# A change to a kernel

A Trainium2 kernel in raw Bass. Each change is traced through the code before it is run; then its result is given, and at the end why.

## The inputs

From the reference program:

~~~python
D_MODEL = 1024
BATCH = 1
SEQ = 512
DEPTH = 2
CHUNK = 64
RMS_EPS = 1e-6
SSM_GROUP = 16
SSM_WIDTH = D_MODEL // 4
SSM_GROUPS = SSM_WIDTH // SSM_GROUP
SSM_STATE = 64
GMLP_HEADS = 4
GMLP_HEAD_DIM = 64
GMLP_WIDTH = GMLP_HEADS * GMLP_HEAD_DIM
GMLP_BLOCK = 128
ATT_HEADS = 8
ATT_HEAD_DIM = 64
ATT_WIDTH = ATT_HEADS * ATT_HEAD_DIM
KV_RANK = 128
IDX_HEADS = 4
IDX_DIM = 64
TOPK_MAX = 256
Q_BLOCK = 128
MIX_WIDTH = SSM_WIDTH + GMLP_WIDTH + ATT_WIDTH
IN_SIZES = (SSM_WIDTH, GMLP_WIDTH, GMLP_WIDTH, ATT_WIDTH, KV_RANK, IDX_HEADS * IDX_DIM, IDX_DIM, IDX_HEADS)
IN_WIDTH = sum(IN_SIZES)
IN_SPLITS = [sum(IN_SIZES[:i + 1]) for i in range(len(IN_SIZES) - 1)]
PEER_HEADS = 8
PEER_KEY_DIM = 128
PEER_N_KEYS = 128
PEER_N_EXPERTS = PEER_N_KEYS * PEER_N_KEYS
PEER_TOPK = 16
PEER_TOKEN_BLOCK = 128
kernel_name = "hybrid_s5_gmlp_dsa_peer_adaln"
~~~

The reference program's inputs, by name, type and shape:

~~~text
x: float32 [1, 512, 1024]
c: float32 [1, 1024]
norm1_g: float32 [2, 1024]
norm2_g: float32 [2, 1024]
w_mod: float32 [2, 1024, 6144]
b_mod: float32 [2, 6144]
w_in: float32 [2, 1024, 1732]
ssm_a_re_log: float32 [2, 16, 64]
ssm_a_im: float32 [2, 16, 64]
ssm_b_re: float32 [2, 16, 64, 16]
ssm_b_im: float32 [2, 16, 64, 16]
ssm_c_re: float32 [2, 16, 16, 64]
ssm_c_im: float32 [2, 16, 16, 64]
ssm_d: float32 [2, 256]
ssm_log_dt: float32 [2, 16]
ssm_w_glu: float32 [2, 256, 256]
ssm_b_glu: float32 [2, 256]
gmlp_w_sp: float32 [2, 4, 128, 128]
gmlp_b_sp: float32 [2, 4, 128]
kv_norm_g: float32 [2, 128]
w_uk: float32 [2, 8, 64, 128]
w_uv: float32 [2, 8, 128, 64]
w_out: float32 [2, 1024, 1024]
peer_w_q: float32 [2, 1024, 1024]
peer_k1: float32 [2, 128, 64]
peer_k2: float32 [2, 128, 64]
peer_u: float32 [2, 16384, 1024]
peer_v: float32 [2, 16384, 1024]
final_g: float32 [1024]
~~~

## The kernel

This version passes the check below. Parts that the changes do not touch are left out, as marked.

~~~python
import math
from contextlib import ExitStack
import concourse.bass as bass
from concourse import mybir
F32 = mybir.dt.float32
I32 = mybir.dt.int32
U32 = mybir.dt.uint32
ALU = mybir.AluOpType
ACT = mybir.ActivationFunctionType
AXX = mybir.AxisListType.X
D = 1024
T = 128
SEQ = 512
NB = SEQ // T
DEPTH = 2
KT = D // 128
EPS = 1e-6
IN_W = 1732
AH, AHD, RANK = 8, 64, 128
IH = 4
TOPK = 128
PH, PK, NKEY = 8, 16, 128
HK = PH * PK
NEXP = NKEY * NKEY
NR = 8
GB = 4
NBAT = HK // GB
AHEAD = NR // GB
NEG = -1e30
GONE = -3e38
GELU_A, GELU_S = 0.044715, math.sqrt(2.0 / math.pi)
C_V, C_Q, C_CKV, C_QI, C_KI, C_WI = 512, 768, 1280, 1408, 1664, 1728
GROUPS = [(0, 512), (512, 512), (1024, 512), (1536, IN_W - 1536)]
SHIFT1, SCALE1, GATE1, SHIFT2, SCALE2, GATE2 = range(6)
NAMES = """x_in ss1 h_ready hT_ps hT_sb proj_ps proj_sb ki_cached bu_ps bu_used prods y_ps glu_in glu_th
yg_ready z_ps z_th vn_ready ckvn_ready g_ps mix_ready ckvT_ps ckv_cached sc_ps relu_sb qa_ps qa_sb
lg_ps lg_used nmax exp_done p_ready pt_ps pt_sb o_ps o_sb yc_ps yc_sb out_ps x1_ready ss2 h2_ready
h2T_ps h2T_sb pq_ps pq_sb s_ps top_ready gexp routed chain act_pre act_th w_ready diag_ready dots
mixed xn_ready x_stored x1_loaded x1_saved cc_exp crep_ready e_ready e_ps mod_ps mod_added params c_loaded w_l0 w_l1
gain_in state_re debug""".split()
def build(nc, A, out, debug=None):
    ctx = ExitStack()
    with ctx:
        def sb(name, cols, dt=F32, rows=128):
            return ctx.enter_context(nc.sbuf_tensor(name, [rows, cols], dt))
        def ps(name, cols):
            return ctx.enter_context(nc.psum_tensor(name, [128, cols], F32))
# ... lines 48 to 78 left out
        py = ps("py", D)
        pj = [ps("pj0", 512), ps("pj1", 512)]
        pw = ps("pw", 4 * 512)
        x_mid = nc.dram_tensor("x_mid", [SEQ, D], F32, kind="Internal").ap()
        x_mix = nc.dram_tensor("x_mix", [SEQ, D], F32, kind="Internal").ap()
        ux = A["peer_u"].rearrange("l e d -> (l e) d")
        vx = A["peer_v"].rearrange("l e d -> (l e) d")
        def col(i, n=1):
            return cols[:, i:i + n]
        SS1, RS1, SS2, RS2, B128, LIMP, PCOL, HALF, ODD = range(9)
        V5, R5, MU, DEN, NM, RD, WSC, DSK, BGH, CACT, EVEN = 9, 14, 19, 23, 31, 39, 47, 51, 53, 55, 63
        S = {n: ctx.enter_context(nc.semaphore(n)) for n in NAMES}
        nums = sorted(s.num for s in S.values())
        assert nums == list(range(nums[0], nums[0] + len(nums)))
        arrive = ctx.enter_context(nc.semaphore("arrive"))
        go = {e: ctx.enter_context(nc.semaphore("go_" + e)) for e in ("pool", "act", "pe", "dve")}
        landU = [ctx.enter_context(nc.semaphore(f"landU{i}")) for i in range(NR)]
        landV = [ctx.enter_context(nc.semaphore(f"landV{i}")) for i in range(NR)]
        consts = ctx.enter_context(nc.semaphore("consts"))
        LAND = 16 * HK // NR
        NPAR = 35
        def meet(eng, name):
            eng.drain().then_inc(arrive, 1)
            eng.wait_ge(go[name], 1)
            eng.sem_inc(go[name], -1)
        def legs(eng, leg):
            if debug:
                leg(0, 0, True, None, 0)
                if debug == "two":
                    leg(0, 1, True, None, 0)
                return
            leg(0, 0, True, None, 0)
            with eng.Fori(1, NB) as b:
                leg(0, b, True, (0, b - 1), (b - 1) * LAND)
            leg(1, 0, True, (0, NB - 1), (NB - 1) * LAND)
            with eng.Fori(1, NB) as b:
                leg(1, b, True, (1, b - 1), (b + (NB - 1)) * LAND)
            leg(1, 0, False, (1, NB - 1), (2 * NB - 1) * LAND)
        block = ctx.enter_context(nc.Block())
        def is_first(b):
            return isinstance(b, int) and b == 0
# ... lines 120 to 133 left out
                def rows(ring, land, src, j, freed, idx):
                    for k in range(j * GB, (j + 1) * GB):
                        if k >= NR and g is not None:
                            pool.wait_ge(freed, k - NR + 1)
                        pool.indirect_dma_start(
                            out=ring[k % NR][:, :], out_offset=None, in_=src,
                            in_offset=bass.IndirectOffsetOnAxis(ap=idx[:, k % HK:k % HK + 1], axis=0),
                        ).then_inc(land[k % NR], 16)
# ... lines 142 to 156 left out
        def _(a):
            def leg(l, b, mixers, g, before):
                done = [0]
                def gathered(n):
                    if g is None:
                        return
                    while done[0] < n:
                        j = done[0]
                        if j < NBAT:
                            a.wait_ge(S["act_pre"], j + 1)
                            a.activation(atmp[:, (j % 2) * GB:(j % 2 + 1) * GB], atmp[:, (j % 2) * GB:(j % 2 + 1) * GB],
                                         ACT.Tanh, scale=GELU_S).then_inc(S["act_th"], 1)
                        if j >= 1:
                            a.wait_ge(S["w_ready"], j)
                            for k in range((j - 1) * GB, j * GB):
                                if k >= GB:
                                    a.wait_ge(S["mixed"], k - GB + 1)
                                a.activation(diag[:, (k % GB) * 128:(k % GB + 1) * 128], ident[:, :], ACT.Copy,
                                             scale=wbat[:, k % (2 * GB):k % (2 * GB) + 1]).then_inc(S["diag_ready"], 1)
                        done[0] += 1
                def copy(dst, src, sem):
                    a.activation(dst, src, ACT.Copy).then_inc(S[sem], 1)
                if mixers:
# ... lines 180 to 184 left out
                        gathered(2)
                        a.wait_ge(S["mod_added"], 24)
                    a.activation(hh[:, :], xs[:, :], ACT.Square, accum_out=col(SS1)).then_inc(S["ss1"], 1)
                    gathered(3)
                    for n in range(2):
                        a.wait_ge(S["hT_ps"], n + 1)
                        copy(hT[:, n * 512:(n + 1) * 512], pj[n][:, :], "hT_sb")
                    for n in range(4):
                        a.wait_ge(S["proj_ps"], n + 1)
                        wide = 512 if n < 3 else 260
                        copy(pr[:, n * 512:n * 512 + wide], pj[n % 2][:, 0:wide], "proj_sb")
                        if n < 3:
                            gathered(4 + n)
                    copy(kiT_all[:, bass.ds(b * T, T)], pj[1][:, 128:256], "ki_cached")
                    gathered(8)
                    a.wait_ge(S["ckvT_ps"], 1)
                    copy(ckvT_all[:, bass.ds(b * T, T)], pj[1][:, 256:384], "ckv_cached")
                    copy(ckv_all[:, bass.ds(b * T, T)], wk[:, 1664:1792], "ckv_cached")
                    a.wait_ge(S["glu_in"], 1)
                    a.activation(wk[:, 256:512], wk[:, 256:512], ACT.Tanh, scale=GELU_S).then_inc(S["glu_th"], 1)
                    gathered(9)
                    a.wait_ge(S["z_ps"], 1)
                    for j in range(2):
                        a.activation(wk[:, 512 + j * 128:640 + j * 128], pj[0][:, 256 + j * 128:384 + j * 128], ACT.Tanh,
# ... lines 209 to 214 left out
                        a.wait_ge(S["qa_ps"], n + 1)
                        a.activation(hh[:, n * 512:(n + 1) * 512], pj[n][:, :], ACT.Copy,
                                     scale=AHD ** -0.5).then_inc(S["qa_sb"], 1)
                    gathered(16)
                    def evac_p(h):
                        a.wait_ge(S["pt_ps"], h + 1)
                        if h >= 2:
                            a.wait_ge(S["o_ps"], h - 1)
                        copy(hT[:, (h % 2) * 512:(h % 2 + 1) * 512], pj[h % 2][:, :], "pt_sb")
                        if h in (3, 7):
                            a.wait_ge(S["o_ps"], h + 1)
                            if h == 3:
                                a.wait_ge(S["mix_ready"], 2)
                            copy(pr[:, (h // 4) * 512:(h // 4 + 1) * 512], pw[:, 1024:1536], "o_sb")
                    for h in range(AH):
# ... lines 230 to 233 left out
                                     ACT.Exp, bias=col(NM + h), accum_out=col(DEN + h)).then_inc(S["exp_done"], 1)
                        if h >= 1:
                            evac_p(h - 1)
                        gathered(16 + h // 2)
                    evac_p(AH - 1)
                    a.wait_ge(S["yc_ps"], 1)
                    copy(mixT[:, 512:1024], pw[:, 1536:2048], "yc_sb")
                    gathered(20)
                    a.wait_ge(S["x1_ready"], 2)
                    gathered(21)
                    a.activation(wk[:, 1024:2048], xs[:, :], ACT.Square, accum_out=col(SS2)).then_inc(S["ss2"], 1)
                    gathered(23)
                    for n in range(2):
                        a.wait_ge(S["h2T_ps"], n + 1)
                        copy(hT[:, n * 512:(n + 1) * 512], pj[n][:, :], "h2T_sb")
                    for n in range(2):
                        a.wait_ge(S["pq_ps"], n + 1)
                        copy(pr[:, n * 512:(n + 1) * 512], pj[n][:, :], "pq_sb")
                        if n == 0:
                            gathered(24)
                    gathered(29)
                    a.wait_ge(S["top_ready"], 1)
                    a.activation(gate_w[:, :], gate_w[:, :], ACT.Exp).then_inc(S["gexp"], 1)
                gathered(NBAT + 1)
# ... lines 258 to 260 left out
        def _(t):
            t.wait_ge(consts, 9)
            def leg(l, b, mixers, g, before):
                done = [0]
                def gathered(n):
                    if g is None:
                        return
                    while done[0] < n:
                        j = done[0]
                        if j >= 1:
                            for k in range((j - 1) * GB, j * GB):
                                t.wait_ge(S["diag_ready"], k + 1)
                                t.wait_ge(landV[k % NR], before + 16 * (k // NR + 1))
                                for c in range(2):
                                    mm = t.matmul(py[:, c * 512:(c + 1) * 512], diag[:, (k % GB) * 128:(k % GB + 1) * 128],
                                                  ringV[k % NR][:, c * 512:(c + 1) * 512], start=k == 0, stop=k == HK - 1)
                                mm.then_inc(S["mixed"], 1)
                        done[0] += 1
                def turn(dst, src, last=None):
                    m = t.transpose(dst, src, ident[:, :])
                    if last:
                        m.then_inc(S[last], 1)
                wn = [0]
                def weights():
                    n = wn[0]
                    wn[0] += 1
                    t.wait_ge(S[f"w_l{n % 2}"], 16 * (n // 2 + 1))
                    return wring[n % 2]
                if mixers:
# ... lines 290 to 315 left out
                    def across(dst, wt, gc, c0, width, last=None):
                        for k in range(KT):
                            mm = t.matmul(dst, wt[:, k * gc + c0:k * gc + c0 + width], hT[:, k * 128:(k + 1) * 128],
                                          start=k == 0, stop=k == KT - 1)
                        return mm
                    def along(dst, wt, gc, c0, width):
                        for k in range(KT):
                            mm = t.matmul(dst, hT[:, k * 128:(k + 1) * 128], wt[:, k * gc + c0:k * gc + c0 + width],
                                          start=k == 0, stop=k == KT - 1)
                        return mm
                    wt = weights()
                    for f in range(4):
                        mm = across(pj[0][:, f * 128:(f + 1) * 128], wt, 512, f * 128, 128)
                    mm.then_inc(S["proj_ps"], 1)
                    gathered(3)
                    wt = weights()
                    along(pj[1][:, 0:256], wt, 512, 0, 256)
                    for f in range(2):
# ... lines 334 to 340 left out
                                              BB[32 * q:32 * q + 32, j * 128:(j + 1) * 128],
                                              pr[32 * q:32 * q + 32, j * 128:(j + 1) * 128], start=True, stop=True)
                    mm.then_inc(S["bu_ps"], 1)
                    gathered(4)
                    wt = weights()
                    for f in range(2):
                        across(pj[0][:, f * 128:(f + 1) * 128], wt, 512, f * 128, 128)
                    along(pj[0][:, 256:384], wt, 512, 256, 128)
                    across(pj[0][:, 384:512], wt, 512, 384, 128).then_inc(S["proj_ps"], 1)
                    gathered(5)
                    wt = weights()
                    gc = GROUPS[3][1]
                    t.wait_ge(S["proj_sb"], 2)
                    across(pj[1][:, 0:128], wt, gc, 0, 128)
                    across(pj[1][0:64, 128:256], wt, gc, 128, 64)
                    across(pj[1][64:128, 128:256], wt, gc, 128, 64)
                    along(pj[1][:, 256:260], wt, gc, 192, 4).then_inc(S["proj_ps"], 1)
                    gathered(6)
                    t.wait_ge(S["prods"], 1)
                    t.wait_ge(S["proj_sb"], 3)
                    for j in range(2):
# ... lines 362 to 365 left out
                            for i, (C, at) in enumerate(((CCre, 0), (nCre, 2048), (nCim, 1024), (nCim, 3072))):
                                mm = t.matmul(dst, C[:, cs], wk[:, at + m * 128:at + (m + 1) * 128], start=i == 0, stop=i == 3)
                    mm.then_inc(S["y_ps"], 1)
                    gathered(7)
                    t.wait_ge(S["vn_ready"], 1)
                    t.wait_ge(S["ki_cached"], 1)
                    for h in range(4):
# ... lines 373 to 376 left out
                    t.wait_ge(S["ckvn_ready"], 1)
                    t.wait_ge(S["mix_ready"], 1)
                    turn(pj[1][:, 256:384], wk[:, 1664:1792], "ckvT_ps")
                    gathered(8)
                    t.wait_ge(S["yg_ready"], 1)
                    for jo in range(2):
                        for ji in range(2):
# ... lines 384 to 398 left out
                            mm = t.matmul(pj[n][:, i * 128:(i + 1) * 128], wuk[64 * n:64 * n + 64, i * 128:(i + 1) * 128],
                                          pr[64 * n:64 * n + 64, at:at + 128], start=True, stop=True)
                        mm.then_inc(S["qa_ps"], 1)
                    gathered(15)
                    t.wait_ge(S["relu_sb"], 4)
                    t.wait_ge(S["qa_sb"], 2)
                    def logits(h):
                        if h >= 2:
                            t.wait_ge(S["lg_used"], h - 1)
                        q = hh[:, (h % 2) * 512 + (h // 2) * 128:(h % 2) * 512 + (h // 2 + 1) * 128]
                        t.matmul(pw[:, (h % 2) * 512:(h % 2 + 1) * 512], q, ckvT_all[:, :],
                                 start=True, stop=True).then_inc(S["lg_ps"], 1)
                    def values(h):
                        t.wait_ge(S["p_ready"], h + 1)
                        if h >= 2:
                            t.wait_ge(S["pt_sb"], h - 1)
                        for s in range(4):
                            turn(pj[h % 2][:, s * 128:(s + 1) * 128], wk[:, 3072 + (h % 2) * 512 + s * 128:3200 + (h % 2) * 512 + s * 128],
                                 "pt_ps" if s == 3 else None)
                        t.wait_ge(S["pt_sb"], h + 1)
                        if h == 4:
                            t.wait_ge(S["o_sb"], 1)
                        for s in range(4):
                            mm = t.matmul(pw[:, 1024 + (h % 4) * 128:1152 + (h % 4) * 128], ckv_all[:, s * 128:(s + 1) * 128],
                                          hT[:, (h % 2) * 512 + s * 128:(h % 2) * 512 + (s + 1) * 128], start=s == 0, stop=s == 3)
                        mm.then_inc(S["o_ps"], 1)
                    for h in range(AH):
                        logits(h)
                        if h >= 1:
                            values(h - 1)
                        gathered(15 + h // 2)
                    values(AH - 1)
                    t.wait_ge(S["o_sb"], 2)
                    for h in range(AH):
                        mm = t.matmul(pw[64 * (h % 2):64 * (h % 2) + 64, 1536 + (h // 2) * 128:1664 + (h // 2) * 128],
                                      wuv[:, h * 64:(h + 1) * 64], pr[:, h * 128:(h + 1) * 128], start=True, stop=True)
                    mm.then_inc(S["yc_ps"], 1)
                    gathered(19)
                    t.wait_ge(S["yc_sb"], 1)
                    for n in range(2):
                        wt = weights()
                        for k in range(KT):
                            mm = t.matmul(pj[n][:, :], mixT[:, k * 128:(k + 1) * 128], wt[:, k * 512:(k + 1) * 512],
                                          start=k == 0, stop=k == KT - 1)
                        mm.then_inc(S["out_ps"], 1)
                    gathered(22)
                    t.wait_ge(S["h2_ready"], 1)
                    for k in range(KT):
                        turn(pj[k // 4][:, (k % 4) * 128:(k % 4 + 1) * 128], hh[:, k * 128:(k + 1) * 128],
                             "h2T_ps" if k % 4 == 3 else None)
                    t.wait_ge(S["h2T_sb"], 2)
                    for n in range(2):
                        wt = weights()
                        for f in range(4):
                            mm = across(pj[n][:, f * 128:(f + 1) * 128], wt, 512, f * 128, 128)
                        mm.then_inc(S["pq_ps"], 1)
                        if n == 0:
                            gathered(23)
                    t.wait_ge(S["pq_sb"], 2)
                    for half in range(2):
                        for f in range(PH):
                            mm = t.matmul(pw[:, (half * 8 + f) * 128:(half * 8 + f + 1) * 128], pr[64 * half:64 * half + 64, f * 128:(f + 1) * 128],
                                          kT[64 * half:64 * half + 64, :], start=True, stop=True)
                    mm.then_inc(S["s_ps"], 1)
                    gathered(28)
                gathered(NBAT + 1)
                meet(t, "pe")
            legs(t, leg)
        @block.vector
        def _(v):
# ... lines 469 to 479 left out
            def leg(l, b, mixers, g, before):
                done, chained = [0], [0]
                def link(ins):
                    chained[0] += 1
                    ins.then_inc(S["chain"], 1)
                    v.wait_ge(S["chain"], chained[0])
                def note(ins):
                    chained[0] += 1
                    ins.then_inc(S["chain"], 1)
                def settled():
                    v.wait_ge(S["chain"], chained[0])
                def weigh(j):
                    v.wait_ge(S["act_th"], j + 1)
                    s = slice((j % 2) * GB, (j % 2 + 1) * GB)
                    link(v.scalar_tensor_tensor(wbat[:, s], atmp[:, s], 1.0, abat[:, s], ALU.add, ALU.mult))
                    v.tensor_tensor(wbat[:, s], wbat[:, s], gate_g[:, j * GB:(j + 1) * GB], ALU.mult).then_inc(S["w_ready"], 1)
                def gathered(n):
                    if g is None:
                        return
                    while done[0] < n:
                        j = done[0]
                        if j < NBAT:
                            s = slice((j % 2) * GB, (j % 2 + 1) * GB)
                            for k in range(j * GB, (j + 1) * GB):
                                v.wait_ge(landU[k % NR], before + 16 * (k // NR + 1))
                                c = k % (2 * GB)
                                v.tensor_tensor_reduce(out=ringU[k % NR][:, :], in0=ringU[k % NR][:, :], in1=h2g[:, :],
                                                       scale=1.0, scalar=0.0, op0=ALU.mult, op1=ALU.add,
                                                       accum_out=abat[:, c:c + 1]).then_inc(S["dots"], 1)
                            v.wait_ge(S["dots"], (j + 1) * GB)
                            link(v.tensor_tensor(atmp[:, s], abat[:, s], abat[:, s], ALU.mult))
                            link(v.tensor_scalar(atmp[:, s], atmp[:, s], GELU_A, 1.0, ALU.mult, ALU.add))
                            v.tensor_tensor(atmp[:, s], atmp[:, s], abat[:, s], ALU.mult).then_inc(S["act_pre"], 1)
                        if j >= 1:
                            if j >= 3:
                                v.wait_ge(S["diag_ready"], (j - 2) * GB)
                            weigh(j - 1)
                        done[0] += 1
                def rsqrt(dst, src, bits):
                    tmp = bits.bitcast(F32)
                    link(v.tensor_scalar(bits, src.bitcast(I32), 1, None, ALU.logical_shift_right))
                    link(v.tensor_scalar(dst.bitcast(I32), bits, -1.0, float(0x5f3759df), ALU.mult, ALU.add))
                    for _ in range(3):
                        link(v.tensor_tensor(tmp, dst, dst, ALU.mult))
                        link(v.tensor_tensor(tmp, tmp, src, ALU.mult))
                        link(v.tensor_scalar(tmp, tmp, -0.5, 1.5, ALU.mult, ALU.add))
                        link(v.tensor_tensor(dst, dst, tmp, ALU.mult))
                def sm8(i):
                    return sm[:, i * 8:(i + 1) * 8]
# ... lines 529 to 629 left out
                    def by8(x):
                        return x.unsqueeze(2).broadcast_to([128, 8, 16])
                    def v3(x):
                        return x.rearrange("p (m h) -> p m h", m=8)
# ... lines 634 to 681 left out
                def mod(i, c0=0, n=D):
                    return modb[:, i * D + c0:i * D + c0 + n]
                def normed(ss, rs, scale, shift, ready):
                    link(v.tensor_scalar(col(ss), col(ss), 1.0 / D, EPS, ALU.mult, ALU.add))
                    rsqrt(col(rs), col(ss), it[:, 2:3])
                    link(v.scalar_tensor_tensor(hh[:, :], xs[:, :], col(rs), mod(scale), ALU.mult, ALU.mult))
                    v.tensor_tensor(hh[:, :], hh[:, :], mod(shift), ALU.add).then_inc(S[ready], 1)
                def mixer():
# ... lines 690 to 694 left out
                    gathered(1)
                    v.wait_ge(S["ss1"], 1)
                    normed(SS1, RS1, SCALE1, SHIFT1, "h_ready")
                    gathered(5)
                    v.wait_ge(S["bu_ps"], 1)
                    pq = pw[:, :].rearrange("p (q r x) -> p q r x", q=4, r=2)
                    bre, bim = pq[:, :, 0, :], pq[:, :, 1, :]
                    def q4(x):
                        return x.rearrange("p (q x) -> p q x", q=4)
                    t1, t2, t3, t4 = (wk[:, i * D:(i + 1) * D] for i in range(4))
                    cosq, sinq = q4(cosT[:, :]), q4(sinT[:, :])
# ... lines 706 to 710 left out
                    note(v.tensor_tensor(t1, t1, t2, ALU.add))
                    v.wait_ge(S["bu_used"], 1)
                    link(v.tensor_tensor(t3, t3, t4, ALU.subtract))
                    gathered(6)
                    for m in range(8):
                        ms = slice(m * 128, (m + 1) * 128)
                        mg = m8[:, m:m + 1].broadcast_to([128, 128])
                        note(v.tensor_tensor_scan(t2[:, ms], mg, t1[:, ms], state[:, m:m + 1], ALU.mult, ALU.add))
                        note(v.tensor_tensor_scan(t4[:, ms], mg, t3[:, ms], state[:, 8 + m:9 + m], ALU.mult, ALU.add))
                    settled()
                    gathered(7)
                    note(v.tensor_tensor(t1, t2, cosT[:, :], ALU.mult))
                    note(v.tensor_tensor(t3, t4, sinT[:, :], ALU.mult))
                    settled()
                    note(v.tensor_tensor(t2, t2, sinT[:, :], ALU.mult))
                    link(v.tensor_tensor(t4, t4, cosT[:, :], ALU.mult))
                    def last(x):
                        return x.rearrange("p (m t) -> p m t", m=8)[:, :, T - 1]
# ... lines 729 to 733 left out
                    def h4(x):
                        return x.rearrange("p (h d) -> p h d", h=4)
                    def bc4(x):
                        return x.unsqueeze(2).broadcast_to([128, 4, 64])
# ... lines 738 to 747 left out
                    rsqrt(col(R5, 5), col(V5, 5), it[:, 3:8])
                    v.tensor_tensor(h4(vc), h4(vc), bc4(col(R5, 4)), ALU.mult).then_inc(S["vn_ready"], 1)
                    v.scalar_tensor_tensor(wk[:, 1664:1792], ckv, col(R5 + 4), kvg[:, :], ALU.mult, ALU.mult).then_inc(S["ckvn_ready"], 1)
                    gathered(8)
                    v.wait_ge(S["g_ps"], 1)
                    v.tensor_tensor(mixT[:, 256:512], pj[1][:, 0:256], pr[:, 256:512], ALU.mult).then_inc(S["mix_ready"], 1)
                    y, yt = wk[:, 0:256], wk[:, 256:512]
# ... lines 755 to 761 left out
                    v.wait_ge(S["glu_th"], 1)
                    link(v.scalar_tensor_tensor(y, yt, 1.0, y, ALU.add, ALU.mult))
                    v.tensor_scalar(y, y, 0.5, None, ALU.mult).then_inc(S["yg_ready"], 1)
                    gathered(9)
                    v.wait_ge(S["z_th"], 2)
                    link(v.scalar_tensor_tensor(yt, wk[:, 512:768], 1.0, y, ALU.add, ALU.mult))
                    v.tensor_scalar(mixT[:, 0:256], yt, 0.5, None, ALU.mult).then_inc(S["mix_ready"], 1)
# ... lines 769 to 779 left out
                        link(v.scalar_tensor_tensor(sc, wk[:, 2048 + h * 512:2560 + h * 512], col(WSC + h), sc, ALU.mult, ALU.add))
                    link(v.tensor_tensor(sc, sc, am, ALU.add))
                    link(v.tensor_tensor(nd, am, nd, ALU.add))
                    gathered(10)
                    for r in range(TOPK // 8):
                        link(v.max(val[:, 0:8], sc))
                        link(v.match_replace(sc, val[:, 0:8], sc, GONE))
                        gathered(10 + (r + 1) * 6 // 16)
                    link(v.tensor_scalar(D_, sc, -2e38, NEG, ALU.is_gt, ALU.mult))
                    link(v.tensor_tensor(D_, D_, nd, ALU.add))
                    def scale_p(h):
                        v.wait_ge(S["exp_done"], h + 1)
                        link(v.reciprocal(col(RD + h), col(DEN + h)))
                        P = wk[:, 3072 + (h % 2) * 512:3584 + (h % 2) * 512]
                        v.tensor_scalar(P, P, col(RD + h), None, ALU.mult).then_inc(S["p_ready"], 1)
                    for h in range(AH):
# ... lines 796 to 798 left out
                        L = wk[:, 2048 + (h % 2) * 512:2560 + (h % 2) * 512]
# ... lines 800 to 802 left out
                        v.tensor_reduce(col(NM + h), L, AXX, ALU.max, negate=True).then_inc(S["nmax"], 1)
                        if h >= 1:
                            scale_p(h - 1)
                        gathered(16 + h // 2)
                    scale_p(AH - 1)
                    gathered(20)
                    for n in range(2):
                        v.wait_ge(S["out_ps"], n + 1)
                        ns = slice(n * 512, (n + 1) * 512)
                        link(v.tensor_tensor(wk[:, ns], pj[n][:, :], mod(GATE1, n * 512, 512), ALU.mult))
                        v.tensor_tensor(xs[:, ns], xs[:, ns], wk[:, ns], ALU.add).then_inc(S["x1_ready"], 1)
                    v.wait_ge(S["x1_ready"], 2)
                    gathered(21)
                    v.wait_ge(S["ss2"], 1)
                    normed(SS2, RS2, SCALE2, SHIFT2, "h2_ready")
                    gathered(24)
                    v.wait_ge(S["s_ps"], 1)
                    s16 = pw[:, :].rearrange("p (f n) -> p f n", f=16)
                    r16 = wk[:, 2048:4096].rearrange("p (f n) -> p f n", f=16)
# ... lines 822 to 826 left out
                    for f in range(16):
                        note(v.max_index(i16[:, f, 0:8], v16[:, f, 0:8], s16[:, f, :]))
                        note(v.match_replace(r16[:, f, :], v16[:, f, 0:8], s16[:, f, :], GONE))
                        if f % 8 == 7:
                            gathered(25 + f // 8)
                    settled()
                    for f in range(16):
                        note(v.max(v16[:, f, 8:16], r16[:, f, :]))
                    settled()
                    for f in range(16):
                        note(v.max_index(i16[:, f, 8:16], v16[:, f, 8:16], r16[:, f, :]))
                    settled()
                    gathered(27)
                    cand = wk[:, 0:2048].rearrange("p (h a b) -> p h a b", h=8, a=16)
                    va = val[:, 0:128].unsqueeze(2).broadcast_to([128, 128, 16]).rearrange("p (h a) b -> p h a b", h=8)
                    vb2 = val[:, 128:256].rearrange("p (h b) -> p h b", h=8).unsqueeze(2).broadcast_to([128, 8, 16, 16])
# ... lines 843 to 853 left out
                        note(v.max_index(cp8[:, h, 0:8], cv8[:, h, 0:8], c8[:, h, :]))
                        note(v.match_replace(d8[:, h, :], cv8[:, h, 0:8], c8[:, h, :], GONE))
                    settled()
                    gathered(28)
                    for h in range(PH):
                        note(v.max(cv8[:, h, 8:16], d8[:, h, :]))
                    settled()
                    for h in range(PH):
                        note(v.max_index(cp8[:, h, 8:16], cv8[:, h, 8:16], d8[:, h, :]))
                    settled()
                    gathered(29)
                    gw8 = gate_w[:, :].rearrange("p (h k) -> p h k", h=8)
                    v.tensor_tensor(gw8, cv8, cv8[:, :, 0:1].broadcast_to([128, 8, 16]), ALU.subtract).then_inc(S["top_ready"], 1)
                    pa, pb = hT[:, 768:896].bitcast(I32), hT[:, 896:1024].bitcast(I32)
# ... lines 868 to 879 left out
                    for src, half, dst in ((af, 0, e1), (bf, 1, e2)):
                        link(v.tensor_tensor(eq, src.unsqueeze(2).broadcast_to([128, 128, 16]),
                                             iota16[:, :].unsqueeze(1).broadcast_to([128, 128, 16]), ALU.is_equal))
                        keys = ixf[:, half * 128:(half + 1) * 128].rearrange("p (h a) -> p h a", h=8)
                        link(v.tensor_tensor(eq4, eq4, keys.unsqueeze(2).broadcast_to([128, 8, 16, 16]), ALU.mult))
                        link(v.tensor_reduce(dst, eq, AXX, ALU.add))
                        gathered(30)
                    link(v.tensor_scalar(e1, e1, float(NKEY), float(l * NEXP), ALU.mult, ALU.add))
                    link(v.tensor_tensor(e1, e1, e2, ALU.add))
                    link(v.tensor_copy(idx_w[:, :], e1))
# ... lines 890 to 924 left out
            def bcast(row, n=128):
                return row.partition_broadcast(n)
# ... lines 927 to 930 left out
                def weights(src, c0, width):
                    n = wn[0]
                    wn[0] += 1
                    if n >= 2:
                        sem, count = users[n - 2]
                        sp.wait_ge(S[sem], count)
                    sp.dma_start(wring[n % 2][:, 0:KT * width].rearrange("p (k c) -> p k c", k=KT),
                                 src.rearrange("(k p) c -> p k c", p=128)[:, :, c0:c0 + width]).then_inc(S[f"w_l{n % 2}"], 16)
                def par(dst, src):
                    sp.dma_start(dst, src, allow_slow_non_contiguous=True).then_inc(S["params"], 16)
                    npar[0] += 1
# ... lines 942 to 1015 left out
_INS = ["x", "c", "norm1_g", "norm2_g", "w_mod", "b_mod", "w_in", "ssm_a_re_log", "ssm_a_im", "ssm_b_re",
# ... lines 1017 to 1019 left out
DEBUG = None
def kernel(**inputs):
# ... lines 1022 to 1026 left out
    for name in _INS:
        a = np.ascontiguousarray(inputs[name])
        arrays[f"in_{name}"] = a
        A[name] = nc.dram_tensor(f"in_{name}", a.shape, mybir.dt.from_np(a.dtype), kind="ExternalInput").ap()
    out = nc.dram_tensor("out", (1, SEQ, D), F32, kind="ExternalOutput").ap()
# ... lines 1032 to 1035 left out
~~~

## The check

Each version is built for the chip and then run in the instruction-level simulator with its race detector on. The run must end, and the outputs must be finite and agree with the reference within bounds. A version can fail by a data race, a semaphore race, a deadlock, NaN or inf, wrong values, a read of memory that it has not written, or a refusal by the build. The simulator fills memory that was never written with NaN and refuses most reads of bytes that still belong to an earlier tile.

## Change 1, to the kernel above

~~~diff
--- before.py
+++ after.py
@@ -32,6 +32,15 @@
 C_V, C_Q, C_CKV, C_QI, C_KI, C_WI = 512, 768, 1280, 1408, 1664, 1728
 GROUPS = [(0, 512), (512, 512), (1024, 512), (1536, IN_W - 1536)]
 SHIFT1, SCALE1, GATE1, SHIFT2, SCALE2, GATE2 = range(6)
+PACE = {
+    "start": [3], "projected": [4, 5, 6, 7], "states": [8], "gated": [9],
+    "picked": [10 + (r + 1) * 6 // 16 for r in range(16)],
+    "heads": [16 + (3 * h + 1) // 4 for h in range(8)],
+    "values": [22], "x1": [23], "h2": [25], "queries": [25],
+    "routing": [26, 27, 28, 28, 29, 30],
+}
+def upto(stage, i=0):
+    return PACE[stage][i]
 NAMES = """x_in ss1 h_ready hT_ps hT_sb proj_ps proj_sb ki_cached bu_ps bu_used prods y_ps glu_in glu_th
 yg_ready z_ps z_th vn_ready ckvn_ready g_ps mix_ready ckvT_ps ckv_cached sc_ps relu_sb qa_ps qa_sb
 lg_ps lg_used nmax exp_done p_ready pt_ps pt_sb o_ps o_sb yc_ps yc_sb out_ps x1_ready ss2 h2_ready
@@ -185,7 +194,7 @@
                         gathered(2)
                         a.wait_ge(S["mod_added"], 24)
                     a.activation(hh[:, :], xs[:, :], ACT.Square, accum_out=col(SS1)).then_inc(S["ss1"], 1)
-                    gathered(3)
+                    gathered(upto("start"))
                     for n in range(2):
                         a.wait_ge(S["hT_ps"], n + 1)
                         copy(hT[:, n * 512:(n + 1) * 512], pj[n][:, :], "hT_sb")
@@ -194,15 +203,15 @@
                         wide = 512 if n < 3 else 260
                         copy(pr[:, n * 512:n * 512 + wide], pj[n % 2][:, 0:wide], "proj_sb")
                         if n < 3:
-                            gathered(4 + n)
+                            gathered(upto("projected", n))
                     copy(kiT_all[:, bass.ds(b * T, T)], pj[1][:, 128:256], "ki_cached")
-                    gathered(8)
+                    gathered(upto("states"))
                     a.wait_ge(S["ckvT_ps"], 1)
                     copy(ckvT_all[:, bass.ds(b * T, T)], pj[1][:, 256:384], "ckv_cached")
                     copy(ckv_all[:, bass.ds(b * T, T)], wk[:, 1664:1792], "ckv_cached")
                     a.wait_ge(S["glu_in"], 1)
                     a.activation(wk[:, 256:512], wk[:, 256:512], ACT.Tanh, scale=GELU_S).then_inc(S["glu_th"], 1)
-                    gathered(9)
+                    gathered(upto("gated"))
                     a.wait_ge(S["z_ps"], 1)
                     for j in range(2):
                         a.activation(wk[:, 512 + j * 128:640 + j * 128], pj[0][:, 256 + j * 128:384 + j * 128], ACT.Tanh,
@@ -215,7 +224,7 @@
                         a.wait_ge(S["qa_ps"], n + 1)
                         a.activation(hh[:, n * 512:(n + 1) * 512], pj[n][:, :], ACT.Copy,
                                      scale=AHD ** -0.5).then_inc(S["qa_sb"], 1)
-                    gathered(16)
+                    gathered(upto("picked", 15))
                     def evac_p(h):
                         a.wait_ge(S["pt_ps"], h + 1)
                         if h >= 2:
@@ -234,15 +243,15 @@
                                      ACT.Exp, bias=col(NM + h), accum_out=col(DEN + h)).then_inc(S["exp_done"], 1)
                         if h >= 1:
                             evac_p(h - 1)
-                        gathered(16 + h // 2)
+                        gathered(upto("heads", h))
                     evac_p(AH - 1)
                     a.wait_ge(S["yc_ps"], 1)
                     copy(mixT[:, 512:1024], pw[:, 1536:2048], "yc_sb")
-                    gathered(20)
+                    gathered(upto("values"))
                     a.wait_ge(S["x1_ready"], 2)
-                    gathered(21)
+                    gathered(upto("x1"))
                     a.activation(wk[:, 1024:2048], xs[:, :], ACT.Square, accum_out=col(SS2)).then_inc(S["ss2"], 1)
-                    gathered(23)
+                    gathered(upto("h2"))
                     for n in range(2):
                         a.wait_ge(S["h2T_ps"], n + 1)
                         copy(hT[:, n * 512:(n + 1) * 512], pj[n][:, :], "h2T_sb")
@@ -250,8 +259,8 @@
                         a.wait_ge(S["pq_ps"], n + 1)
                         copy(pr[:, n * 512:(n + 1) * 512], pj[n][:, :], "pq_sb")
                         if n == 0:
-                            gathered(24)
-                    gathered(29)
+                            gathered(upto("queries"))
+                    gathered(upto("routing", 4))
                     a.wait_ge(S["top_ready"], 1)
                     a.activation(gate_w[:, :], gate_w[:, :], ACT.Exp).then_inc(S["gexp"], 1)
                 gathered(NBAT + 1)
@@ -327,7 +336,7 @@
                     for f in range(4):
                         mm = across(pj[0][:, f * 128:(f + 1) * 128], wt, 512, f * 128, 128)
                     mm.then_inc(S["proj_ps"], 1)
-                    gathered(3)
+                    gathered(upto("projected", 0) - 1)
                     wt = weights()
                     along(pj[1][:, 0:256], wt, 512, 0, 256)
                     for f in range(2):
@@ -341,13 +350,13 @@
                                               BB[32 * q:32 * q + 32, j * 128:(j + 1) * 128],
                                               pr[32 * q:32 * q + 32, j * 128:(j + 1) * 128], start=True, stop=True)
                     mm.then_inc(S["bu_ps"], 1)
-                    gathered(4)
+                    gathered(upto("projected", 1) - 1)
                     wt = weights()
                     for f in range(2):
                         across(pj[0][:, f * 128:(f + 1) * 128], wt, 512, f * 128, 128)
                     along(pj[0][:, 256:384], wt, 512, 256, 128)
                     across(pj[0][:, 384:512], wt, 512, 384, 128).then_inc(S["proj_ps"], 1)
-                    gathered(5)
+                    gathered(upto("projected", 2) - 1)
                     wt = weights()
                     gc = GROUPS[3][1]
                     t.wait_ge(S["proj_sb"], 2)
@@ -355,7 +364,7 @@
                     across(pj[1][0:64, 128:256], wt, gc, 128, 64)
                     across(pj[1][64:128, 128:256], wt, gc, 128, 64)
                     along(pj[1][:, 256:260], wt, gc, 192, 4).then_inc(S["proj_ps"], 1)
-                    gathered(6)
+                    gathered(upto("projected", 3) - 1)
                     t.wait_ge(S["prods"], 1)
                     t.wait_ge(S["proj_sb"], 3)
                     for j in range(2):
@@ -366,7 +375,7 @@
                             for i, (C, at) in enumerate(((CCre, 0), (nCre, 2048), (nCim, 1024), (nCim, 3072))):
                                 mm = t.matmul(dst, C[:, cs], wk[:, at + m * 128:at + (m + 1) * 128], start=i == 0, stop=i == 3)
                     mm.then_inc(S["y_ps"], 1)
-                    gathered(7)
+                    gathered(upto("states") - 1)
                     t.wait_ge(S["vn_ready"], 1)
                     t.wait_ge(S["ki_cached"], 1)
                     for h in range(4):
@@ -377,7 +386,7 @@
                     t.wait_ge(S["ckvn_ready"], 1)
                     t.wait_ge(S["mix_ready"], 1)
                     turn(pj[1][:, 256:384], wk[:, 1664:1792], "ckvT_ps")
-                    gathered(8)
+                    gathered(upto("gated") - 1)
                     t.wait_ge(S["yg_ready"], 1)
                     for jo in range(2):
                         for ji in range(2):
@@ -399,7 +408,7 @@
                             mm = t.matmul(pj[n][:, i * 128:(i + 1) * 128], wuk[64 * n:64 * n + 64, i * 128:(i + 1) * 128],
                                           pr[64 * n:64 * n + 64, at:at + 128], start=True, stop=True)
                         mm.then_inc(S["qa_ps"], 1)
-                    gathered(15)
+                    gathered(upto("picked", 15) - 1)
                     t.wait_ge(S["relu_sb"], 4)
                     t.wait_ge(S["qa_sb"], 2)
                     def logits(h):
@@ -426,14 +435,14 @@
                         logits(h)
                         if h >= 1:
                             values(h - 1)
-                        gathered(15 + h // 2)
+                        gathered(upto("heads", h) - 1)
                     values(AH - 1)
                     t.wait_ge(S["o_sb"], 2)
                     for h in range(AH):
                         mm = t.matmul(pw[64 * (h % 2):64 * (h % 2) + 64, 1536 + (h // 2) * 128:1664 + (h // 2) * 128],
                                       wuv[:, h * 64:(h + 1) * 64], pr[:, h * 128:(h + 1) * 128], start=True, stop=True)
                     mm.then_inc(S["yc_ps"], 1)
-                    gathered(19)
+                    gathered(upto("values") - 1)
                     t.wait_ge(S["yc_sb"], 1)
                     for n in range(2):
                         wt = weights()
@@ -441,7 +450,7 @@
                             mm = t.matmul(pj[n][:, :], mixT[:, k * 128:(k + 1) * 128], wt[:, k * 512:(k + 1) * 512],
                                           start=k == 0, stop=k == KT - 1)
                         mm.then_inc(S["out_ps"], 1)
-                    gathered(22)
+                    gathered(upto("h2") - 1)
                     t.wait_ge(S["h2_ready"], 1)
                     for k in range(KT):
                         turn(pj[k // 4][:, (k % 4) * 128:(k % 4 + 1) * 128], hh[:, k * 128:(k + 1) * 128],
@@ -453,14 +462,14 @@
                             mm = across(pj[n][:, f * 128:(f + 1) * 128], wt, 512, f * 128, 128)
                         mm.then_inc(S["pq_ps"], 1)
                         if n == 0:
-                            gathered(23)
+                            gathered(upto("queries") - 1)
                     t.wait_ge(S["pq_sb"], 2)
                     for half in range(2):
                         for f in range(PH):
                             mm = t.matmul(pw[:, (half * 8 + f) * 128:(half * 8 + f + 1) * 128], pr[64 * half:64 * half + 64, f * 128:(f + 1) * 128],
                                           kT[64 * half:64 * half + 64, :], start=True, stop=True)
                     mm.then_inc(S["s_ps"], 1)
-                    gathered(28)
+                    gathered(upto("routing", 4) - 1)
                 gathered(NBAT + 1)
                 meet(t, "pe")
             legs(t, leg)
@@ -695,7 +704,7 @@
                     gathered(1)
                     v.wait_ge(S["ss1"], 1)
                     normed(SS1, RS1, SCALE1, SHIFT1, "h_ready")
-                    gathered(5)
+                    gathered(upto("projected", 1))
                     v.wait_ge(S["bu_ps"], 1)
                     pq = pw[:, :].rearrange("p (q r x) -> p q r x", q=4, r=2)
                     bre, bim = pq[:, :, 0, :], pq[:, :, 1, :]
@@ -711,14 +720,14 @@
                     note(v.tensor_tensor(t1, t1, t2, ALU.add))
                     v.wait_ge(S["bu_used"], 1)
                     link(v.tensor_tensor(t3, t3, t4, ALU.subtract))
-                    gathered(6)
+                    gathered(upto("projected", 2))
                     for m in range(8):
                         ms = slice(m * 128, (m + 1) * 128)
                         mg = m8[:, m:m + 1].broadcast_to([128, 128])
                         note(v.tensor_tensor_scan(t2[:, ms], mg, t1[:, ms], state[:, m:m + 1], ALU.mult, ALU.add))
                         note(v.tensor_tensor_scan(t4[:, ms], mg, t3[:, ms], state[:, 8 + m:9 + m], ALU.mult, ALU.add))
                     settled()
-                    gathered(7)
+                    gathered(upto("projected", 3))
                     note(v.tensor_tensor(t1, t2, cosT[:, :], ALU.mult))
                     note(v.tensor_tensor(t3, t4, sinT[:, :], ALU.mult))
                     settled()
@@ -748,7 +757,7 @@
                     rsqrt(col(R5, 5), col(V5, 5), it[:, 3:8])
                     v.tensor_tensor(h4(vc), h4(vc), bc4(col(R5, 4)), ALU.mult).then_inc(S["vn_ready"], 1)
                     v.scalar_tensor_tensor(wk[:, 1664:1792], ckv, col(R5 + 4), kvg[:, :], ALU.mult, ALU.mult).then_inc(S["ckvn_ready"], 1)
-                    gathered(8)
+                    gathered(upto("states"))
                     v.wait_ge(S["g_ps"], 1)
                     v.tensor_tensor(mixT[:, 256:512], pj[1][:, 0:256], pr[:, 256:512], ALU.mult).then_inc(S["mix_ready"], 1)
                     y, yt = wk[:, 0:256], wk[:, 256:512]
@@ -762,7 +771,7 @@
                     v.wait_ge(S["glu_th"], 1)
                     link(v.scalar_tensor_tensor(y, yt, 1.0, y, ALU.add, ALU.mult))
                     v.tensor_scalar(y, y, 0.5, None, ALU.mult).then_inc(S["yg_ready"], 1)
-                    gathered(9)
+                    gathered(upto("gated"))
                     v.wait_ge(S["z_th"], 2)
                     link(v.scalar_tensor_tensor(yt, wk[:, 512:768], 1.0, y, ALU.add, ALU.mult))
                     v.tensor_scalar(mixT[:, 0:256], yt, 0.5, None, ALU.mult).then_inc(S["mix_ready"], 1)
@@ -780,11 +789,11 @@
                         link(v.scalar_tensor_tensor(sc, wk[:, 2048 + h * 512:2560 + h * 512], col(WSC + h), sc, ALU.mult, ALU.add))
                     link(v.tensor_tensor(sc, sc, am, ALU.add))
                     link(v.tensor_tensor(nd, am, nd, ALU.add))
-                    gathered(10)
+                    gathered(upto("gated") + 1)
                     for r in range(TOPK // 8):
                         link(v.max(val[:, 0:8], sc))
                         link(v.match_replace(sc, val[:, 0:8], sc, GONE))
-                        gathered(10 + (r + 1) * 6 // 16)
+                        gathered(upto("picked", r))
                     link(v.tensor_scalar(D_, sc, -2e38, NEG, ALU.is_gt, ALU.mult))
                     link(v.tensor_tensor(D_, D_, nd, ALU.add))
                     def scale_p(h):
@@ -803,19 +812,19 @@
                         v.tensor_reduce(col(NM + h), L, AXX, ALU.max, negate=True).then_inc(S["nmax"], 1)
                         if h >= 1:
                             scale_p(h - 1)
-                        gathered(16 + h // 2)
+                        gathered(upto("heads", h))
                     scale_p(AH - 1)
-                    gathered(20)
+                    gathered(upto("values"))
                     for n in range(2):
                         v.wait_ge(S["out_ps"], n + 1)
                         ns = slice(n * 512, (n + 1) * 512)
                         link(v.tensor_tensor(wk[:, ns], pj[n][:, :], mod(GATE1, n * 512, 512), ALU.mult))
                         v.tensor_tensor(xs[:, ns], xs[:, ns], wk[:, ns], ALU.add).then_inc(S["x1_ready"], 1)
                     v.wait_ge(S["x1_ready"], 2)
-                    gathered(21)
+                    gathered(upto("x1"))
                     v.wait_ge(S["ss2"], 1)
                     normed(SS2, RS2, SCALE2, SHIFT2, "h2_ready")
-                    gathered(24)
+                    gathered(upto("h2"))
                     v.wait_ge(S["s_ps"], 1)
                     s16 = pw[:, :].rearrange("p (f n) -> p f n", f=16)
                     r16 = wk[:, 2048:4096].rearrange("p (f n) -> p f n", f=16)
@@ -828,7 +837,7 @@
                         note(v.max_index(i16[:, f, 0:8], v16[:, f, 0:8], s16[:, f, :]))
                         note(v.match_replace(r16[:, f, :], v16[:, f, 0:8], s16[:, f, :], GONE))
                         if f % 8 == 7:
-                            gathered(25 + f // 8)
+                            gathered(upto("routing", f // 8))
                     settled()
                     for f in range(16):
                         note(v.max(v16[:, f, 8:16], r16[:, f, :]))
@@ -836,7 +845,7 @@
                     for f in range(16):
                         note(v.max_index(i16[:, f, 8:16], v16[:, f, 8:16], r16[:, f, :]))
                     settled()
-                    gathered(27)
+                    gathered(upto("routing", 2))
                     cand = wk[:, 0:2048].rearrange("p (h a b) -> p h a b", h=8, a=16)
                     va = val[:, 0:128].unsqueeze(2).broadcast_to([128, 128, 16]).rearrange("p (h a) b -> p h a b", h=8)
                     vb2 = val[:, 128:256].rearrange("p (h b) -> p h b", h=8).unsqueeze(2).broadcast_to([128, 8, 16, 16])
@@ -854,14 +863,14 @@
                         note(v.max_index(cp8[:, h, 0:8], cv8[:, h, 0:8], c8[:, h, :]))
                         note(v.match_replace(d8[:, h, :], cv8[:, h, 0:8], c8[:, h, :], GONE))
                     settled()
-                    gathered(28)
+                    gathered(upto("routing", 3))
                     for h in range(PH):
                         note(v.max(cv8[:, h, 8:16], d8[:, h, :]))
                     settled()
                     for h in range(PH):
                         note(v.max_index(cp8[:, h, 8:16], cv8[:, h, 8:16], d8[:, h, :]))
                     settled()
-                    gathered(29)
+                    gathered(upto("routing", 4))
                     gw8 = gate_w[:, :].rearrange("p (h k) -> p h k", h=8)
                     v.tensor_tensor(gw8, cv8, cv8[:, :, 0:1].broadcast_to([128, 8, 16]), ALU.subtract).then_inc(S["top_ready"], 1)
                     pa, pb = hT[:, 768:896].bitcast(I32), hT[:, 896:1024].bitcast(I32)
@@ -883,7 +892,7 @@
                         keys = ixf[:, half * 128:(half + 1) * 128].rearrange("p (h a) -> p h a", h=8)
                         link(v.tensor_tensor(eq4, eq4, keys.unsqueeze(2).broadcast_to([128, 8, 16, 16]), ALU.mult))
                         link(v.tensor_reduce(dst, eq, AXX, ALU.add))
-                        gathered(30)
+                        gathered(upto("routing", 5))
                     link(v.tensor_scalar(e1, e1, float(NKEY), float(l * NEXP), ALU.mult, ALU.add))
                     link(v.tensor_tensor(e1, e1, e2, ALU.add))
                     link(v.tensor_copy(idx_w[:, :], e1))
~~~

### Trace

1. Hunks in order.
- `PACE` and `upto` are added at module level: Python integers only, no buffer or semaphore.
- ACT: `gathered` arguments are start 3, projected 4/5/6, states 8, gated 9, picked 16, heads, values 22 (was 20), x1 23 (was 21), h2 25 (was 23), queries 25 (was 24), routing 29.
- PE: 3, 4, 5, 6, 7, 8, 15, heads-1, 21 (was 19), 24 (was 22), 24 (was 23), 28.
- DVE: 5, 6, 7, 8, 9, 10, picked, heads, 22 (was 20), 23 (was 21), 25 (was 24), routing 26/27/28/28/29/30 (was 25/26/27/28/29/30).
- Everything reached through `gathered`: `act_pre`, `act_th`, `w_ready`, `diag_ready`, `mixed`, `dots`, `landU`, `landV`, `chain`; `ringU/V`, `abat`, `atmp`, `wbat`, `diag`, `py`, `h2g`, `gate_g`, `ident`.

2. Table values. `picked` is `10 + (r + 1) * 6 // 16`, textually the old expression; r=15 gives 16. `heads` is `16 + (3*h+1)//4`: 16, 17, 17, 18, 19, 20, 20, 21 for h=0..7. The old values were 16, 16, 17, 17, 18, 18, 19, 19. PE gets 15, 16, 16, 17, 18, 19, 19, 20. Indices used are `projected` 0..3, `picked` 0..15, `heads` 0..7 and `routing` 0..5, all inside their lists. No `IndexError` arises, and targets never decrease. Only positions from head 1 to routing move.

3. Dependencies of one batch iteration j.
- DVE j: `landU`, dots, then `act_pre` j+1. If j>=3 it waits `diag_ready` (j-2)*4, then `weigh(j-1)` waits `act_th` j and gives `w_ready` j.
- ACT j: waits `act_pre` j+1, gives `act_th` j+1, waits `w_ready` j, then waits `mixed` `k - GB + 1` for k in batch j-1, so up to (j-1)*4.
- PE j: waits `diag_ready` up to 4j and `landV` of batch j-1, gives `mixed` up to 4j.

So DVE `gathered(n)` needs ACT through iteration n-3 and the tanh of iteration n-2. ACT `gathered(n)` needs DVE `gathered(n)` and PE `gathered(n-1)`. PE `gathered(n)` needs ACT `gathered(n)`. The Pool's V gathers need `mixed` two batches back if `freed` is that semaphore. Its exact order is in left-out lines 142-156.

4. Can the head loop lock? Head 1, N=17: DVE does `nmax` 2, then `scale_p(0)` (`exp_done` 1, given by ACT at head 0), then iteration 16, which needs `act_th` 16 from ACT iteration 15. ACT ran that in `gathered(16)` before the loop. ACT at head 1 gives `exp_done` 2 and runs `evac_p(0)`, waiting `pt_ps` 1. PE gives that in `values(0)` after `p_ready` 1, which precedes DVE's `gathered(17)`. Then ACT iteration 16 needs `mixed` 60..., precisely (16-1)*4=60, from PE iteration 15, that is PE `gathered(16)`. PE reaches it at head 1 after `pt_sb` 1, which `evac_p(0)` gives first. PE iteration 15 needs `diag_ready` 60, from ACT iteration 15, done. Closed.

5. Middle and last heads. Heads 3, 4 and 5 now step by one each: 18, 19, 20. At h=5, DVE iteration 19 needs `act_th` 19, from ACT iteration 18 in its head 4 call (19). ACT iteration 19 needs `mixed` 72 from PE iteration 18, in PE's head 5 call (19), preceded by `values(4)`. That one waits `o_sb` 1, which `evac_p(3)` gave at ACT's head 4, before `gathered(19)`. `evac_p(3)` waits `o_ps` 4, from `values(3)` at PE head 4, before PE's `gathered(18)`. At that time `values(3)` waits `pt_sb` 4, given earlier inside the same `evac_p(3)`. No ring. At h=7, DVE 21 needs ACT iteration 19's tanh, done. ACT iteration 20 needs `mixed` 76 from PE iteration 19 (PE 20), after `values(6)`, whose `pt_sb` 7 comes before ACT's call.

6. Correction to a number in the last step: ACT iteration j needs `mixed` (j-1)*4, so iteration 20 needs 76 and iteration 19 needs 72. Both stand as written. The PE iteration supplying it is j-1: 19 and 18.

7. After the heads, value 22. DVE runs `scale_p(7)` then iteration 21, needing `act_th` 21 from ACT iteration 20 at head 7. ACT runs `evac_p(7)`, waits `yc_ps`, gives `yc_sb`, then iteration 21 needs `mixed` 80 from PE iteration 20. PE's `gathered(21)` stands after `yc_ps` and before `t.wait_ge(S["yc_sb"], 1)`; it needs `diag_ready` 80 from ACT iteration 20, done. Closed.

8. x1 23. Does ACT's iteration 22, which stands before `ss2`, need a PE batch that stands behind `h2_ready`? It needs `mixed` 84, PE iteration 21. After `gathered(21)` PE issues the output matmuls, gives `out_ps` 2, then enters `gathered(24)`, placed before `t.wait_ge(S["h2_ready"], 1)`. Iteration 21 there needs `diag_ready` 84 from ACT iteration 21, in `gathered(22)`. So `mixed` 84 arrives, ACT finishes 23 and issues `ss2`. DVE's iteration 22 needs only `act_th` 22. Closed by the position of PE's call.

9. h2 25. ACT's `gathered(25)` follows `ss2`; iterations 23 and 24 need `act_pre` 24, 25 and `mixed` 88, 92. DVE waits `ss2`, gives `h2_ready`, then runs 23 and 24, needing `act_th` 23, 24 from ACT iterations 22 and 23. PE iterations 22 and 23, in its call of 24, need `diag_ready` 88 and 92 from ACT iterations 22 and 23. ACT iteration 24 needs `mixed` 92 from PE iteration 23. Chain: ACT 23 -> PE 23 -> ACT 24. PE then goes on to `turn`, and ACT to its `h2T_ps` waits. No engine waits on a later one.

10. Queries and routing. ACT's 25 and PE's 24 are no-ops. After `pq_sb` 2 PE gives `s_ps` and enters `gathered(28)`; ACT enters 29. DVE runs iteration 25 after f=7 and 26 after f=15, then 27, a no-op at the second 28, then iteration 28. ACT iteration 28 needs `mixed` 108 from PE iteration 27, in PE's call of 28. `top_ready` comes after DVE 29 and needs nothing from ACT beyond iteration 27. Closed. Final `gathered(NBAT + 1)` drains every engine to 33, so totals seen by `meet` are unchanged.

11. Rings with Pool. If V batch n-1 were issued before U batch n-1, DVE `gathered(n)` would need `mixed` of batch n-3, PE `gathered(n-1)`. Steps 4 to 9 show PE reaching that without DVE's iteration n-1: head 5 gives 19 for n=20, and 24 for n=25. The hidden order need not be known for this much.

12. Do data hazards appear from the new interleaving? The first leg has `g` None, where `gathered` returns at once, so printed mixer ordering cannot lean on batch waits. Batch buffers are separate names from `wk`, `hh`, `hT`, `pr`, `pj`, `pw`. PSUM is `py` (2 banks), `pj` (2), `pw` (4), so PE batch writes share no bank with reads of `pj` or `pw`. Reuse inside the batch chain is position-free: `wbat` by `diag_ready` (j-2)*4, `diag` by `mixed` k-3.

13. `chain`: in the f loop `gathered` is called amid `note`s. `link` increments and waits for the full `chained[0]`, all from DVE, so the count covers outstanding notes. The dropped batch at the fourth routing slot follows `settled()`, so no mixer value loses its wait. The Trainium skill's stale-read warning for consecutive DVE ops, under "The DRAIN you can't avoid", is met by `settled()` there.

14. Weighing: arithmetic and order within each accumulation are unchanged; only interleaving moves. The riskiest new place is ACT's `gathered(23)` and `gathered(25)` around `ss2`, closed by PE's `gathered(upto("h2") - 1)` standing before `t.wait_ge(S["h2_ready"], 1)`. Left-out Pool and leg lines are the remaining doubt. The forecast is a pass.

Verdict before the run: it passes the check (chance of passing: 94 in 100).

### Result

The version passed the check.

## Why change 1 passed

A near version deadlocked:

~~~text
DeadlockException: Deadlock detected!
simulate(): machine quiescent with 53 timeline(s) still parked — deadlock:
  core 0 I-11980: parked on SemWait { wait: SyncWait { sync_type: semaphore, id: 146, ant_name: Some("s_ps"), wait_mode: sem_ge_imm, wait_value: Some(1), wait_reg: None }, receive_overhead_ns: 7 }
  core 0 I-16052: parked on SemWait { wait: SyncWait { sync_type: semaphore, id: 149, ant_name: Some("routed"), wait_mode: sem_ge_imm, wait_value: Some(1), wait_reg: None }, receive_overhead_ns: 0 }
[cut]
~~~

From that version to this one:

~~~diff
--- before.py
+++ after.py
@@ -37,5 +37,5 @@
     "picked": [10 + (r + 1) * 6 // 16 for r in range(16)],
     "heads": [16 + (3 * h + 1) // 4 for h in range(8)],
-    "values": [22], "x1": [23], "h2": [24], "queries": [25],
+    "values": [22], "x1": [23], "h2": [25], "queries": [25],
     "routing": [26, 27, 28, 28, 29, 30],
 }
~~~

The place most easily broken is the `queries` call. Only ACT and PE have one. DVE's last call before `v.wait_ge(S["s_ps"], 1)` is `gathered(upto("h2"))`. ACT's `gathered(upto("queries"))` stands between its two `pq_sb` copies, and `s_ps` needs both, through PE's `t.wait_ge(S["pq_sb"], 2)`. So DVE's `h2` target must be no smaller than ACT's `queries` target. This rule comes from the code.

In the near version `"h2": [24]` stood beside `"queries": [25]`. ACT iteration 24 waits `act_pre` 25. DVE would give that only in its own iteration 24, but its `gathered(24)` ends at iteration 23 and it then waits for `s_ps`. The ring is ACT on `act_pre` 25, DVE on `s_ps` 1, PE on `pq_sb` 2. The message prints I-11980 parked on `s_ps` 1, likely DVE. The `routed` waiter is likely downstream. The rest of the list is cut.

Here `"h2": [25]` makes DVE run iteration 24 before `s_ps`. ACT has already passed iteration 24 before its `h2T_ps` waits, so its `queries` call does nothing. PE's `gathered(upto("h2") - 1)`, now 24, stands before `h2_ready` and supplies `mixed` 92 for ACT's iteration 24. The passing kernel before the change was protected by equality: DVE `gathered(24)` and ACT `gathered(24)`.

On a chip. No chip run of this version is shown, and a pass in the simulator leaves that open.

The trace in hindsight. The forecast was right. Steps 9 and 10 decided it: DVE runs iterations 23 and 24 after `h2_ready`, and ACT's `queries` call is empty. The trace never states that DVE has no `queries` call, and step 14 credits PE's call before `h2_ready` rather than DVE's `gathered(upto("h2"))` before `s_ps`, so the closest ring is closed only implicitly.

Step 8 is false in "DVE's iteration 22 needs only `act_th` 22": it also waits `landU` and `diag_ready` (22-2)*4 = 80. ACT iteration 20 supplies that 80 earlier, so the conclusion stands.

Step 11 argued without the left-out Pool order; step 14 named the left-out Pool and leg lines as the remaining doubt. The pass settles that doubt for the simulator run.

To carry over. When per-engine catch-up targets in a pipelined schedule are moved, compare each engine's target at every blocking wait. An engine with no call at a stage must already have reached, at its previous call, the count its partner needs there, if before its next call it waits for something that comes only after the partner's call.
